# Hybrid transformer: feed-forward, gated mixer, dilated and forgetting attention over 256 tokens

A Trainium2 kernel in Tile, and a series of changes to it. Each change is traced through the code, then its result is given.

The kernel keeps `x` (256 tokens by 1024) in SBUF and runs feed-forward, mixer, dilated-attention and forgetting-attention stages over it. Weights stream in as slabs and are split into a high and a low `F32R` part, and each product adds three matmuls into a PSUM bank; `self.rings` hands out the eight banks by role. In `dilated`, two banded groups and one full group are worked through in halves of eight heads, and the attention steps `T`, `SC`, `U`, `V`, `R` are queued in jobs with `post`, and at most one job runs per `tick` between the slabs of the next projection. Tile derives the semaphores from reads and writes of tiles and banks, and while `self.pe.on` is set, `InOrder` also chains all PE instructions in program order.

## The inputs

The reference program's inputs, by name, type and shape:

~~~text
x: float32 [1, 256, 1024]
positions: int32 [1, 256]
ffn1_norm: float32 [2, 1024]
ffn1_w1: float32 [2, 1024, 5632]
ffn1_w2: float32 [2, 2816, 1024]
mix_norm: float32 [2, 1024]
w_in: float32 [2, 1024, 5792]
b_in: float32 [2, 5792]
lru_conv_w: float32 [2, 4, 512]
lru_conv_b: float32 [2, 512]
lru_w_gate: float32 [2, 8, 64, 128]
lru_b_gate: float32 [2, 8, 128]
lru_lambda: float32 [2, 512]
lru_w_out: float32 [2, 512, 1024]
q_norm: float32 [2, 384]
w_uq: float32 [2, 384, 768]
kv_norm: float32 [2, 256]
w_ukv: float32 [2, 256, 1024]
mla_w_o: float32 [2, 512, 1024]
conv_dw_w: float32 [2, 31, 512]
conv_dw_b: float32 [2, 512]
conv_ln_g: float32 [2, 512]
conv_ln_b: float32 [2, 512]
conv_w_out: float32 [2, 512, 1024]
conv_b_out: float32 [2, 1024]
w_out: float32 [2, 1024, 1024]
ffn2_norm: float32 [2, 1024]
ffn2_w1: float32 [2, 1024, 5632]
ffn2_w2: float32 [2, 2816, 1024]
final_norm: float32 [1024]
a_norm_2: float32 [1, 1024]
a_w_in_2: float32 [1, 1024, 9216]
a_w_out_2: float32 [1, 1024, 1024]
b_norm_2: float32 [1, 1024]
b_w_in_2: float32 [1, 1024, 3088]
b_f_2: float32 [1, 16]
b_w_out_2: float32 [1, 1024, 1024]
ffn_norm_2: float32 [2, 1024]
ffn_w_gu_2: float32 [2, 1024, 5632]
ffn_w_down_2: float32 [2, 2816, 1024]
final_norm_2: float32 [1024]
~~~

## The kernel

This version passes the check below. Parts that the changes do not touch are left out, as marked.

~~~python
import itertools
import math
from contextlib import ExitStack, nullcontext
import numpy as np
import concourse.bass as bass
import concourse.tile as tile
from concourse import mybir
from concourse.masks import make_identity
F32 = mybir.dt.float32
F32R = mybir.dt.float32r
BF16 = mybir.dt.bfloat16
I32 = mybir.dt.int32
AF = mybir.ActivationFunctionType
OP = mybir.AluOpType
AX = mybir.AxisListType
S = 256
D = 1024
NL = 2
DFF = 2816
LRU = 512
QR, KVR, ROPE, NOPE, VD = 384, 256, 32, 64, 64
MH = 8
CC = 512
CW = 31
NH = 16
HD = 64
NEG = -1e30
EPS = 1e-6
COLS = 1024
WARM = 2
ORDER = ("rb glu:0 conv4:0 glu:1 latent conv4:1 lt gelu:0 pump:43 gelu:1 k:0 q:0 rk q:1 rq pump:6 lg:0 narrow "
         "gB:0 lg:1 k:1 pump:5 lg:2 lg:3 h:0 lru pump:14 gB:1 gA:0 h:1 h:2 h:3 gA:1 yB:0 yA:0 gC:0 yB:1 "
         "pump:52 cn cv yA:1 co gC:1 yC:0 yC:1")
def _span(a, b, w):
    return [(c, min(w, b - c)) for c in range(a, b, w)]
def _ffn_chunks():
    out = []
    for c, w in _span(0, DFF, 512):
        out += [(c, w), (DFF + c, w)]
    return out
# ... lines 41 to 48 left out
def _dil_chunks():
    out = []
    for g in (1, 2, 0):
        for hf in range(2):
            for t in range(3):
                out.append((g * 3072 + t * 1024 + hf * 512, 512))
    return out
def _fox_chunks():
    out = []
    for hf in range(2):
        for t in range(3):
            out.append((t * 1024 + hf * 512, 512))
    return out + [(3072, 16)]
WSPEC = {
# ... lines 63 to 80 left out
def _kgroups(name, w):
    kt = WSPEC[name][0] // 128
    n = max(1, min(kt, COLS // w))
    return [(k, min(n, kt - k)) for k in range(0, kt, n)]
def _offset(name, layer, chunk, k0):
    K, chunks = WSPEC[name]
    off = layer * K * sum(w for _, w in chunks)
    off += K * sum(w for _, w in chunks[:chunk])
    return off + 128 * k0 * chunks[chunk][1]
def _pack_weight(name, W):
    K, chunks = WSPEC[name]
    out = []
    for l in range(W.shape[0]):
        V = W[l].reshape(K // 128, 128, W.shape[2])
# ... lines 95 to 98 left out
_VECS = [("ffn1_norm", 8), ("mix_norm", 8), ("ffn2_norm", 8), ("bA", 8), ("bC", 8), ("lcw", 16),
         ("lcb", 4), ("bgr", 4), ("bgi", 4), ("lam", 4), ("dww", 4 * CW), ("dwb", 4), ("lng", 4),
         ("lnb", 4), ("qn", 3), ("kvn", 2)]
_VCOL = {}
# ... lines 103 to 110 left out
NV = _n
def _col(v):
    return np.asarray(v).reshape(-1, 128).T
# ... lines 114 to 133 left out
def _constants():
    t = np.arange(128)[:, None]
    s = np.arange(128)[None, :]
    masks = np.zeros((128, 4, 3, 128), np.float32)
    causal = s <= t
    for g, blocks in enumerate([
# ... lines 140 to 143 left out
        for i, ok in enumerate(blocks):
            masks[:, g, i] = np.where(ok, 0.0, NEG)
    f32 = np.float32
    f1 = np.power(f32(10000.0), -(np.arange(0, ROPE, 2, dtype=f32) / f32(ROPE)))
# ... lines 148 to 151 left out
    pos = [n, (n % 64) * 4 + n // 64, (n % 16) * 16 + n // 16]
    pos = np.stack([q.reshape(2, 128)[i] for q in pos for i in range(2)], axis=1).astype(f32)
    misc = np.concatenate([np.tile(freq, (128, 1)), pos, tri], axis=1)
    return masks.reshape(128, 4 * 384), np.ascontiguousarray(misc.astype(f32))
FM_AT = 56
TM_AT = {256: 8}
RINGS = {
# ... lines 159 to 161 left out
    "pipe": {"m": (0, 1), "q": (2, 3, 6), "s": (4, 5), "o": (7,)},
}
class InOrder:
    def __init__(self, tc):
        self.tc, self.last, self.on = tc, None, False
    def _next(self, ins):
        if self.on:
            self.tc.add_manual_dep(ins.ins, self.last.ins.name,
                                   mybir.DependencyInfo(mybir.DependencyClass.NoSync, mybir.DependencyReason.DATA),
                                   reason="in order")
        self.last = ins
    def matmul(self, *args, **kw):
        self._next(self.tc.nc.tensor.matmul(*args, **kw))
    def transpose(self, *args, **kw):
        self._next(self.tc.nc.tensor.transpose(*args, **kw))
class Pool:
    LINE = 256
    def __init__(self, pool, rest=None):
        self.pool, self.rest = pool, rest
    def tile(self, shape, dtype, name, **kw):
        n = math.prod(shape[1:])
        size = mybir.dt.size(dtype)
        if self.rest is not None and dtype is not F32R:
            return self.rest.tile(list(shape), dtype, name=name, **kw)
        per = self.LINE // size
        if n % per == 0:
            return self.pool.tile(list(shape), dtype, name=name, **kw)
        flat = self.pool.tile([shape[0], -(-n // per) * per], dtype, name=name, **kw)[:, :n]
        if len(shape) == 2:
            return flat
        names = "abcd"[:len(shape) - 1]
        return flat.rearrange(f"p ({' '.join(names)}) -> p {' '.join(names)}", **dict(zip(names, shape[1:])))
class K:
    def __init__(self, ctx, tc, A):
        self.ctx, self.tc, self.nc, self.A = ctx, tc, tc.nc, A
        self.n = 0
        P = lambda n, b=1, **k: Pool(ctx.enter_context(tc.tile_pool(name=n, bufs=b, **k)))
        self.const = P("const")
        self.const.pool.tile([128, 32], F32, name="lead")
        self.xp = P("xp")
        self.wp = P("wp", 3)
        self.sp = ctx.enter_context(tc.tile_pool(name="sp", bufs=2))
        self.sp.tile([128, 48], F32, name="lead2", bufs=1)
        pp = P("pp", space=bass.MemoryType.PSUM)
        self.bank = pp.tile([128, 8, 512], F32, name="bank")
        self.psum("wide")
        self.slabs = 0
        self.pe = InOrder(tc)
        self.now, self.jobs = 0, []
        self.splits = []
    def psum(self, mode):
        self.rings = RINGS[mode]
        self.used = dict.fromkeys(self.rings, 0)
    def ring(self, role):
        if role not in self.rings:
            role = "q"
        r = self.rings[role]
        self.used[role] += 1
        return r[(self.used[role] - 1) % len(r)]
    def mm(self):
        return self.bank[:, self.ring("m"), :]
    def mm2(self):
        i = self.ring("M")
        return self.bank[:, i:i + 2, :S]
    def pt(self, role="q"):
        return self.bank[:, self.ring(role), :]
    def scoped(self, tag):
        es = ExitStack()
        self.n += 1
        p = Pool(*(es.enter_context(self.tc.tile_pool(name=f"{tag}{self.n}{end}", bufs=1)) for end in ("r", "")))
        return es, p
    def vec(self, name, l):
        c, w = _VCOL[name, l]
        return self.cvec[:, c:c + w]
    def row(self, dst, ap, off, n):
        self.nc.sync.dma_start(dst, bass.AP(tensor=ap.tensor, offset=ap.offset + off, ap=[[0, 128], [1, n]]))
    def consts(self):
        nc, A, c = self.nc, self.A, self.const
        self.x = self.xp.tile([128, 2, D], F32, name="x")
        self.ident = c.tile([128, 128], F32, name="ident")
        make_identity(nc, self.ident)
        self.cvec = c.tile([128, NV], F32, name="cvec")
        with self.tc.high_priority():
# ... lines 245 to 248 left out
        self.XH = self.xp.tile([128, 8, S], F32R, name="XH")
        self.XL = self.xp.tile([128, 8, S], F32R, name="XL")
        self.half = c.tile([128, 4], F32, name="half")
        for i, v in enumerate((-0.5, 0.5, 0.5, 1.0)):
            nc.vector.memset(self.half[:, i:i + 1], v)
        self.identb = c.tile([128, 128], BF16, name="identb")
        self.masks = c.tile([128, 4, 384], BF16, name="masks")
        self.misc = c.tile([128, 30 + 128], F32, name="misc")
        self.tri = self.misc[:, 30:]
        self.ones = c.tile([128, 128], F32, name="ones")
        self.cos = c.tile([128, 2, 40], F32, name="cos")
        self.sin = c.tile([128, 2, 40], F32, name="sin")
        for _ in range(WARM):
            p = self.pt()
            for i in range(4):
                self.pe.matmul(p[:, 128 * i:128 * i + 128], self.ident, self.ident, start=True, stop=True)
    def consts2(self, bufs):
        nc, A = self.nc, self.A
        nc.gpsimd.dma_start(self.misc, A["misc"])
        nc.vector.tensor_copy(self.identb, self.ident)
        nc.vector.memset(self.ones, 1.0)
        es, p = self.scoped("cst")
        for i in range(2):
            m = bufs[1 + i][:, :768]
            nc.gpsimd.dma_start(m, A["masks"][:, 768 * i:768 * i + 768])
            nc.gpsimd.dma_start(self.masks[:, 2 * i:2 * i + 2].rearrange("p a b -> p (a b)"), m)
        pi = p.tile([128, 2], I32, name="pi")
        nc.gpsimd.dma_start(pi, A["positions"].rearrange("o (t p) -> p (o t)", p=128))
        pf = p.tile([128, 2], F32, name="pf")
        nc.vector.tensor_copy(pf, pi)
        ang, k, r = (bufs[0][:, 80 * i:80 * i + 80].rearrange("p (t c) -> p t c", t=2) for i in range(3))
        for t in range(2):
            nc.vector.tensor_scalar(ang[:, t, :16], self.misc[:, :16], pf[:, t:t + 1], None, op0=OP.mult)
            for g in range(3):
                nc.vector.tensor_scalar(ang[:, t, 16 + 8 * g:24 + 8 * g], self.misc[:, 16:24],
                                        self.misc[:, 24 + 2 * g + t:25 + 2 * g + t], None, op0=OP.mult)
        magic = 12582912.0
        nc.vector.tensor_scalar(k, ang, 1.0 / (2 * math.pi), magic, op0=OP.mult, op1=OP.add)
        nc.vector.tensor_scalar(k, k, magic, None, op0=OP.subtract)
        c1 = 6.28125
        c2 = float((np.float32(2 * math.pi - c1).view(np.uint32) & np.uint32(0xFFFFF000)).view(np.float32))
        c3 = float(np.float32(2 * math.pi - c1 - c2))
        src = ang
        for c in (c1, c2, c3):
            nc.vector.scalar_tensor_tensor(r, k, -c, src, op0=OP.mult, op1=OP.add)
            src = r
        pi32 = float(np.nextafter(np.float32(math.pi), np.float32(0)))
        nc.vector.tensor_scalar(r, r, pi32, -pi32, op0=OP.min, op1=OP.max)
        nc.scalar.activation(self.sin, r, AF.Sin)
        nc.vector.scalar_tensor_tensor(k, r, -1.0, r, op0=OP.mult, op1=OP.max)
        nc.vector.tensor_scalar(k, k, -1.0, math.pi / 2, op0=OP.mult, op1=OP.add)
        nc.scalar.activation(self.cos, k, AF.Sin)
        es.close()
    def slab(self, name, l, chunk, k0, n, at=0):
# ... lines 303 to 306 left out
        with self.tc.high_priority():
            raw = self.wp.tile([128, COLS], F32, name="raw", bufs=5)
            H, L = (self.wp.tile([128, COLS + 64], F32R, name=n, bufs=3)[:, at:] for n in "HL")
# ... lines 310 to 319 left out
        return v(H), v(L)
    def post(self, delay, job):
        self.jobs.append((self.now + delay, job))
    def tick(self):
        self.now += 1
        if self.jobs and self.jobs[0][0] <= self.now:
            self.jobs.pop(0)[1]()
    def tm(self, name, l, chunks, XH, XL):
# ... lines 328 to 331 left out
        for (k0, n), ci in itertools.product(_kgroups(name, ws[0]), range(len(chunks))):
            H, L = self.slab(name, l, chunks[ci], k0, n, TM_AT.get(ws[ci], 0))
# ... lines 334 to 344 left out
    def fm(self, name, l, chunks, XH, XL):
# ... lines 346 to 348 left out
        for k0, n in _kgroups(name, 256):
            for chunk, p in zip(chunks, ps):
                H, L = self.slab(name, l, chunk, k0, n, FM_AT)
# ... lines 352 to 358 left out
        return ps
    def transpose_split(self, src, k0, n, OH, OL, ko, gain=None, const=None, dil=1):
        nc = self.nc
        for k in range(0, n, 2):
# ... lines 363 to 385 left out
    def pow_rs(self, out, ms):
        n = ms.shape[-1]
        self.nc.gpsimd.tensor_tensor(out, ms, self.half[:, 0:1].to_broadcast([128, n]), op=OP.pow)
    def norm_scale(self, t):
        nc, x = self.nc, self.x
        ss = self.sp.tile([128, 2], F32, name="ss1")
        ms = self.sp.tile([128, 1], F32, name="ms1")
        r = self.sp.tile([128, 1], F32, name="r1")
        for h in range(2):
            scr = self.sp.tile([128, 512], F32, name="scr", bufs=1)
# ... lines 396 to 400 left out
    def norm(self, gain):
        nc, x = self.nc, self.x
        ss = self.sp.tile([128, 2, 2], F32, name="ss")
        ms = self.sp.tile([128, 2], F32, name="ms")
        r = self.sp.tile([128, 2], F32, name="r")
        first = not self.splits
        def square(t, h):
            scr = self.sp.tile([128, 512], F32, name="scr", bufs=1)
            nc.scalar.activation(scr, x[:, t, 512 * h:512 * h + 512], AF.Square, accum_out=ss[:, t, h:h + 1])
        for h in range(2):
            self.transpose_split(x, 4 * h, 4, self.XH, self.XL, 4 * h, gain=gain)
            for t in () if first else range(2):
                square(t, h)
        with self.tc.issue_after(self.splits[7][0].ins) if first else nullcontext():
            for h, t in itertools.product(range(2 if first else 0), range(2)):
                square(t, h)
        nc.vector.tensor_add(ms, ss[:, :, 0], ss[:, :, 1])
        nc.vector.tensor_scalar(ms, ms, 1.0 / D, EPS, op0=OP.mult, op1=OP.add)
        self.pow_rs(r, ms)
        return r
    def norm_twice(self, row, g1, g2, dil):
        nc, x = self.nc, self.x
        es, p = self.scoped("twice")
        gb = p.tile([128, D], F32, name="gb")
        self.row(gb, self.A[row], 0, D)
        gain = self.sp.tile([128, 8], F32, name="gain2", bufs=1)
        nc.vector.tensor_mul(gain, g1, g2)
        ss = self.sp.tile([128, 2, 2, 2], F32, name="ss2", bufs=1)
        ms = self.sp.tile([128, 2, 2], F32, name="ms2", bufs=1)
        r = self.sp.tile([128, 2, 2], F32, name="r2", bufs=1)
        rr = self.sp.tile([128, 2], F32, name="rr", bufs=1)
        for h in range(2):
            self.transpose_split(x, 4 * h, 4, self.XH, self.XL, 4 * h, gain=gain, dil=dil)
            for i in range(2):
                for t in range(2):
                    xs = x[:, t, 512 * h:512 * h + 512]
                    scr = self.sp.tile([128, 512], F32, name="scr", bufs=1)
                    if i:
                        nc.vector.tensor_mul(xs, xs, gb[:, 512 * h:512 * h + 512])
                    nc.scalar.activation(scr, xs, AF.Square, accum_out=ss[:, i, t, h:h + 1])
        nc.vector.tensor_add(ms, ss[:, :, :, 0], ss[:, :, :, 1])
        nc.vector.tensor_scalar(ms[:, 0], ms[:, 0], 1.0 / D, EPS, op0=OP.mult, op1=OP.add)
        self.pow_rs(r[:, 0], ms[:, 0])
        for _ in range(2):
            nc.vector.tensor_mul(ms[:, 1], ms[:, 1], r[:, 0])
        nc.vector.tensor_scalar(ms[:, 1], ms[:, 1], 1.0 / D, EPS, op0=OP.mult, op1=OP.add)
        self.pow_rs(r[:, 1], ms[:, 1])
        nc.vector.tensor_mul(rr, r[:, 0], r[:, 1])
        es.close()
        def scale_x(one):
            rx = self.sp.tile([128, 2], F32, name="rx", bufs=1)
            nc.vector.tensor_scalar(rx, r[:, 0], one, None, op0=OP.mult)
            for t in range(2):
                nc.scalar.activation(x[:, t, :], x[:, t, :], AF.Copy, scale=rx[:, t:t + 1])
        return rr, scale_x
    def ffn(self, gain, w1, w2, l, scale, aside=None):
        nc, x = self.nc, self.x
        self.psum("wide")
        es, p = self.scoped("ffn")
        with self.tc.high_priority() if aside is not None else nullcontext():
            r = self.norm(gain)
        HH, HL = (p.tile([128, 22, S], F32R, name=n) for n in ("HH", "HL"))
        hb = [p.tile([128, 2, 512], F32, name=f"h{i}") for i in range(2)]
        tb = [p.tile([128, 2, 512], F32, name=f"t{i}") for i in range(2)]
        late = []
        for c in range(6):
            w = min(512, DFF - 512 * c)
            if c == 0:
                pg, pu = self.tm(w1, l, [0, 1], self.XH, self.XL)
            else:
                pg, = self.tm(w1, l, [2 * c], self.XH, self.XL)
                if late:
# ... lines 473 to 475 left out
            for t in range(2):
                nc.scalar.activation(tt[:, t, :w], pg[t], AF.Silu, scale=r[:, t:t + 1])
                nc.vector.scalar_tensor_tensor(h[:, t, :w], pu[t], r[:, t:t + 1], tt[:, t, :w], op0=OP.mult, op1=OP.mult)
            late.append(lambda c=c, h=h, w=w: self.transpose_split(h, 0, w // 128, HH, HL, 4 * c))
        for f in late:
            f()
        for c in range(2):
            ps, = self.tm(w2, l, [c], HH, HL)
            for t in range(2):
                xs = x[:, t, 512 * c:512 * c + 512]
                nc.vector.scalar_tensor_tensor(xs, ps[t], scale, xs, op0=OP.mult, op1=OP.add)
            if c == 0 and aside is not None:
                aside([p.tile([128, 2, 512], F32, name=n).rearrange("p t c -> p (t c)") for n in ("h0", "h1", "t1")])
        es.close()
    def log1p_exp(self, p, e, n, tag):
        nc = self.nc
        z = p.tile([128, n], F32, name=tag + "z")
        z2 = p.tile([128, n], F32, name=tag + "y")
        q = p.tile([128, n], F32, name=tag + "q")
# ... lines 495 to 503 left out
        return q
    def rope(self, tmp, dst, src, n, c0, w):
        nc = self.nc
        m = 2 * n * w
        tmp = [tmp[:, m * i:m * i + m].rearrange("p (t n w) -> p t n w", t=2, n=n) for i in range(4)]
        shape = [128, 2, n, w]
        cs = self.cos[:, :, None, c0:c0 + w].to_broadcast(shape)
        sn = self.sin[:, :, None, c0:c0 + w].to_broadcast(shape)
        x1, x2 = src[:, :, :, :w], src[:, :, :, w:2 * w]
        nc.vector.tensor_mul(tmp[0], x1, cs)
        nc.vector.tensor_mul(tmp[1], x2, sn)
        nc.vector.tensor_mul(tmp[2], x2, cs)
        nc.vector.tensor_mul(tmp[3], x1, sn)
        nc.vector.tensor_sub(dst[:, :, :, :w], tmp[0], tmp[1])
        nc.vector.tensor_add(dst[:, :, :, w:2 * w], tmp[2], tmp[3])
    def attend(self, ap, qk, mask, v, nm, den, o, act, local):
# ... lines 520 to 525 left out
        def product(t, a, b, k, **flags):
            self.pe.matmul(sc[:, 128 * a:128 * b], qk[:, 128 * t:128 * t + 128],
                             qk[:, 256 + 128 * k:256 + 128 * (k + b - a)], **flags)
# ... lines 529 to 534 left out
        P = ap.tile([128, 384], F32, name="P", bufs=2 if act else 3)[:, :128 * n]
# ... lines 536 to 541 left out
        PT = ap.tile([128, 384], F32, name="PT", bufs=2 if act else 3)[:, :128 * n]
# ... lines 543 to 546 left out
    def heads(self, ap, which, q, k, w, mask, v, store, act=False, local=False, stats=None):
        nc = self.nc
        for h in which:
            ops = []
            if w == 64:
# ... lines 552 to 556 left out
                qk = ap.tile([128, 512], F32, name="qk", bufs=2)
                nc.scalar.copy(qk, p)
                ops = [qk[0:64, :], qk[64:128, :]]
            else:
                for j in range(2):
# ... lines 562 to 566 left out
                    qk = ap.tile([128, 512], F32, name="qk", bufs=2)
                    nc.scalar.copy(qk[:w, :], p[:w, :])
                    ops.append(qk[:w, :])
            if stats is None:
                nm = ap.tile([128, 2, 2], F32, name="nm", bufs=3)
                den = ap.tile([128, 2, 2], F32, name="den", bufs=3)
# ... lines 573 to 579 left out
    def normalized(self, ap, OH, OL, ko):
        nc = self.nc
        def store(h, o, nm, den):
            rd = ap.tile([128, 2, 2], F32, name="rd", bufs=2)
            O = ap.tile([128, 2, 2, HD], F32, name="O", bufs=2)
            nc.vector.reciprocal(rd, den)
            nc.vector.tensor_mul(O, o, rd[:, :, :, None].to_broadcast([128, 2, 2, HD]))
            self.transpose_split(O.rearrange("p t h d -> p t (h d)"), 0, 1, OH, OL, ko + h // 2)
        return store
    def bcast(self, dst, r):
        nc = self.nc
        p = self.pt()[:, :S]
        for t in range(2):
            self.pe.matmul(p[:, 128 * t:128 * t + 128], r[:, t:t + 1].to_broadcast([128, 128]), self.ident,
                             start=True, stop=True)
        nc.scalar.copy(dst, p)
    def mixer(self, l):
# ... lines 597 to 599 left out
        V = lambda n: self.vec(n, l)
        r = self.norm(V("mix_norm"))
        XH, XL = self.XH, self.XL
        bB = p.tile([128, 672], F32, name="bB")
        self.row(bB, A["b_in"], l * 5792 + 1024, 672)
        wg = p.tile([128, 4, 2, 128], F32, name="wg")
        nc.sync.dma_start(wg.rearrange("p a b c -> p (a b c)"), A["wgate"][l])
        cpad = p.tile([128, 4, 30 + S], F32, name="cpad")
        xpad = p.tile([128, 4, 3 + S], F32, name="xpad")
        nc.vector.memset(cpad[:, :, 0:30], 0.0)
        nc.vector.memset(xpad[:, :, 0:3], 0.0)
        hv = p.tile([128, 24], F32, name="hv")
# ... lines 612 to 617 left out
        la = p.tile([128, 4, 4], F32, name="la")
# ... lines 619 to 626 left out
        pb = p.tile([128, 2, 672], F32, name="pb")
        rb = p.tile([128, S], F32, name="rb")
        rb2 = rb[:, None, :].to_broadcast([128, 2, S])
        ss = p.tile([128, 2, 2], F32, name="ssb")
        rr = p.tile([128, 2, 2], F32, name="rrb")
        rqs = p.tile([128, 2], F32, name="rqs")
        cs = p.tile([128, 4, S], F32, name="cs")
        cs2 = cs.rearrange("p c s -> p (c s)")
        sq = cs2[:, :QR]
        fr = p.tile([128, 10, S], F32R, name="fr")
        cqH, cqL, ckH, ckL = fr[:, 0:3], fr[:, 3:6], fr[:, 6:8], fr[:, 8:10]
        acc = p.tile([128, 4, S], F32, name="acc")
        ta = p.tile([128, 2, S], F32, name="ta")
        tb = p.tile([128, 2, S], F32, name="tb")
        xa = p.tile([128, 4, S], F32, name="xa")
        gel = p.tile([128, 4, S], F32, name="gel")
        gz = p.tile([128, 2, S], F32, name="gz")
        q = p.tile([128, 2, MH, 96], F32, name="q")
        kf = p.tile([128, 2, MH, 96], F32, name="kf")
        v = p.tile([128, 2, MH, VD], F32, name="v")
        kr = cs2[:, 512:512 + 2 * ROPE].rearrange("p (t n w) -> p t n w", t=2, n=1)
        oH = p.tile([128, 4, S], F32R, name="oH")
        oL = p.tile([128, 4, S], F32R, name="oL")
        at4 = p.tile([128, 4, S], F32, name="at4")
        it4 = p.tile([128, 4, S], F32, name="it4")
        yaH, yaL = fr[:, 0:4], fr[:, 4:8]
        ycH = p.tile([128, 4, S], F32R, name="ycH")
        ycL = p.tile([128, 4, S], F32R, name="ycL")
        gt = [p.tile([128, 2, D], F32, name=f"gt{i}") for i in range(2)]
        M = gt[0]
# ... lines 657 to 673 left out
        def latent_t():
            self.transpose_split(pb, 0, 3, cqH, cqL, 0, gain=V("qn"))
            self.transpose_split(pb, 3, 2, ckH, ckL, 0, gain=V("kvn"))
# ... lines 677 to 708 left out
        def queries(c):
            ps, = self.tm("w_uq", l, [c], cqH, cqL)
            for t in range(2):
                nc.scalar.activation(q[:, t, 4 * c:4 * c + 4, :].rearrange("p h d -> p (h d)"), ps[t], AF.Copy, scale=rqs[:, t:t + 1])
        def keys(c):
            ps, = self.tm("w_ukv", l, [c], ckH, ckL)
            for t in range(2):
                pv = ps[t].rearrange("p (h d) -> p h d", h=4)
                nc.scalar.activation(kf[:, t, 4 * c:4 * c + 4, :NOPE], pv[:, :, :NOPE], AF.Copy, scale=rr[:, 1, t:t + 1])
                nc.scalar.activation(v[:, t, 4 * c:4 * c + 4, :], pv[:, :, NOPE:], AF.Copy, scale=rr[:, 1, t:t + 1])
        def rope_q():
            self.rope(cs2, q[:, :, :, NOPE:], q[:, :, :, NOPE:], MH, 0, 16)
        def rope_k():
            self.rope(sq, kr, pb[:, :, None, QR + KVR:], 1, 0, 16)
            nc.vector.tensor_copy(kf[:, :, :, NOPE:], kr.to_broadcast([128, 2, MH, ROPE]))
        def lru_gate(c):
# ... lines 725 to 727 left out
            rt = p.tile([128, S], F32, name="rt", bufs=1)
# ... lines 729 to 745 left out
        def pump(n):
            for c, tap in taps[:n]:
                nc.vector.scalar_tensor_tensor(acc[:, c], cpad[:, c, tap:tap + S], dww[:, tap, c:c + 1], acc[:, c],
                                               op0=OP.mult, op1=OP.add)
            del taps[:n]
        mean = rb
        def conv_norm():
            pm = self.pt()[:, :S]
            for c in range(4):
                self.pe.matmul(pm, self.ones, acc[:, c], start=c == 0, stop=c == 3)
            nc.scalar.activation(mean, pm, AF.Copy, scale=1.0 / CC)
            nc.vector.tensor_sub(acc, acc, mean[:, None, :].to_broadcast([128, 4, S]))
            nc.scalar.activation(cs, acc, AF.Square)
        rl = p.tile([128, 2], F32, name="rl")
# ... lines 760 to 776 left out
        def gate(b, i, n):
            j = (1, 0, 2)[i]
            if n == 0:
                bg[0] = p.tile([128, D], F32, name="bg", bufs=1)
# ... lines 781 to 786 left out
            nc.scalar.activation(g[:, :, ns], g[:, :, ns], AF.Tanh, scale=0.5)
        def combine(name, b, YH, YL, n, bias=None):
            g = gt[b]
            ns = slice(512 * n, 512 * n + 512)
# ... lines 791 to 800 left out
        def combine_c(n):
            if n == 0:
                bg[1] = p.tile([128, D], F32, name="bg", bufs=1)
                self.row(bg[1], A["conv_b_out"], l * D, D)
            combine("conv_w_out", 1, ycH, ycL, n, bias=bg[1])
# ... lines 806 to 831 left out
    def final_gain(self, name):
        self.fin = self.scoped("fin")
        p = self.fin[1]
        self.gain = p.tile([128, D], F32, name="g")
        self.xg = p.tile([128, 2, D], F32, name="xg")
        self.row(self.gain, self.A[name], 0, D)
# ... lines 838 to 853 left out
    def qkv(self, p, name, c0, r, r8, w, X=None, scales=None, after_q=None, each=None):
        nc = self.nc
        q = p.tile([128, 2, 8, w], F32, name="q", bufs=2)
        k = p.tile([128, 2, 8, w], F32, name="k", bufs=2)
        v = p.tile([128, 2, 8, HD], F32, name="v", bufs=2)
# ... lines 859 to 870 left out
    def dilated(self):
# ... lines 872 to 874 left out
        XN = [p.tile([128, 8, S], F32R, name=f"XN{i}") for i in range(2)]
        XP = [p.tile([128, 8, S], F32R, name=f"XP{i}") for i in range(2)]
        rows = p.tile([128, 3, S], F32, name="rows")
        rg = p.tile([128, 3, 2], F32, name="rg")
        r8 = p.tile([128, 3, 2], F32, name="r8")
        one = p.tile([128, 1], F32, name="one")
        def scales():
# ... lines 882 to 893 left out
            nc.vector.tensor_scalar(one, r8[:, 2, 0:1], 1.0, 1.0, op0=OP.min, op1=OP.max)
        def copy(i, dst, src):
            if i:
                nc.vector.tensor_scalar(dst, src, one, None, op0=OP.mult)
            else:
                nc.scalar.activation(dst, src, AF.Copy, scale=one)
        def reorder():
            for i, X in enumerate((self.XH, self.XL)):
                for h in range(2):
                    hs = slice(4 * h, 4 * h + 4)
                    copy(i, XN[i][:, hs].rearrange("p k (i c) -> p k i c", c=4),
                         X[:, hs].bitcast(F32).rearrange("p k (c i) -> p k i c", c=4))
                    copy(i, XP[i][:, hs].rearrange("p k (c i) -> p k c i", c=16),
                         XN[i][:, hs].bitcast(F32).rearrange("p k (i c) -> p k c i", c=16))
            scale_x(one)
        W = 8 * HD + 16
        dram = es.enter_context(self.tc.tile_pool(name="dram", bufs=2, space=bass.MemoryType.DRAM))
        NM = [{0: p.tile([128, 2, 8], F32, name=f"NM{hf}")} for hf in range(2)]
        DN = [{0: p.tile([128, 2, 8], F32, name=f"DN{hf}")} for hf in range(2)]
        Y = {}
        OH, OL = XP
        def front(q, k, qk, h):
            pb = self.pt()
            for i, src in enumerate((q, k)):
                for t in range(2):
                    self.pe.transpose(pb[:, 256 * i + 128 * t:256 * i + 128 * t + 128],
                                      src[:, t, h:h + 2, :].rearrange("p h d -> p (h d)"), self.ident)
            nc.scalar.copy(qk, pb)
        def banded(g, dil, hf, q, k):
            X = p.tile([128, 2, W], F32, name="X", bufs=2)
            Xv = X[:, :, :8 * HD].rearrange("p t (h d) -> p t h d", h=8)
            nm, den = X[:, :, 8 * HD:8 * HD + 8], X[:, :, 8 * HD + 8:]
            qk, P, PT = {}, {}, {}
            def T(i):
                qk[i] = [p.tile([128, 512], F32, name="qk", bufs=4) for _ in range(2)]
                for j in range(2):
                    front(q, k, qk[i][j], 4 * i + 2 * j)
            def SC(i):
                P[i] = p.tile([128, 2, 2, 2, 128], F32, name="P", bufs=2)
                sc = [self.pt("s") for _ in range(2)]
                for e in range(2):
                    self.pe.matmul(sc[e], self.identb, self.masks[:, 1 + g, None, :256].to_broadcast([128, 2, 256]),
                                   start=True, stop=False)
                    sc[e] = sc[e].rearrange("p (j t c) -> p j t c", j=2, t=2)
                for j in range(2):
                    for t in range(2):
                        for e in range(2):
                            w = qk[i][j][64 * e:64 * e + 64]
                            self.pe.matmul(sc[e][:, j, t], w[:, 128 * t:128 * t + 128], w[:, 256 + 128 * t:384 + 128 * t],
                                           start=False, stop=j == t == 1)
                for e in range(2):
                    hs = slice(4 * i + e, 4 * i + 4, 2)
                    nc.vector.tensor_reduce(nm[:, :, hs].rearrange("p t h -> p h t"), sc[e], axis=AX.X, op=OP.max, negate=True)
                    for j in range(2):
                        for t in range(2):
                            h = 4 * i + 2 * j + e
                            nc.scalar.activation(P[i][:, e, j, t], sc[e][:, j, t], AF.Exp, bias=nm[:, t, h:h + 1],
                                                 accum_out=den[:, t, h:h + 1])
            def U(i):
                PT[i] = p.tile([128, 2, 2, 2, 128], F32, name="PT", bufs=2)
                for e in range(2):
                    tp = self.pt().rearrange("p (j t c) -> p j t c", j=2, t=2)
                    for j in range(2):
                        for t in range(2):
                            self.pe.transpose(tp[:, j, t], P[i][:, e, j, t], self.ident)
                    nc.vector.tensor_copy(PT[i][:, e], tp)
            def V(i, v):
                o = self.pt("o").rearrange("p (t h d) -> p t h d", t=2, h=4)
                for j in range(2):
                    for e in range(2):
                        for t in range(2):
                            self.pe.matmul(o[:, t, 2 * j + e, :], PT[i][:, e, j, t], v[:, t, 4 * i + 2 * j + e, :], start=True, stop=True)
                nc.scalar.copy(Xv[:, :, 4 * i:4 * i + 4, :], o)
            def leave():
                T = dram.tile([S, W], F32, name=f"T{g}")
                c = dil // 2
                for t in range(2):
                    nc.gpsimd.dma_start(T.rearrange("(i c) w -> c i w", c=dil)[c * t:c * t + c], X[:, t, :])
                y = p.tile([128, 2, W], F32, name=f"Y{g}", bufs=2)
                nc.gpsimd.dma_start(y, T.rearrange("(t p) w -> p t w", p=128))
                Y[g, hf] = y[:, :, :8 * HD].rearrange("p t (h d) -> p t h d", h=8)
                NM[hf][g] = y[:, :, 8 * HD:8 * HD + 8]
                DN[hf][g] = y[:, :, 8 * HD + 8:]
            early = [lambda: T(0), lambda: (T(1), SC(0)), lambda: (U(0), SC(1))]
            return early, lambda v: [lambda: (V(0, v), U(1)), lambda: (V(1, v), leave())]
        def full(hf, q, k):
            nm, den = NM[hf][0], DN[hf][0]
            qk, P, PT, O = {}, {}, {}, {}
            spans = ((1, 0, 2, 0), (0, 2, 3, 0))
            keys = (0, 1, 0)
            def T(i):
                qk[i] = p.tile([128, 512], F32, name="qk", bufs=4)
                front(q, k, qk[i], 2 * i)
            def SC(i):
                P[i] = p.tile([128, 2, 2, 2, 128], F32, name="P", bufs=2).rearrange("p a b c d -> p (a b c d)")[:, :768].rearrange("p (h c) -> p h c", h=2)
                sc = [self.pt("s")[:, :384] for _ in range(2)]
                for e in range(2):
                    self.pe.matmul(sc[e], self.identb, self.masks[:, 1], start=True, stop=False)
                for t, a, b, c in spans:
                    for e in range(2):
                        w = qk[i][64 * e:64 * e + 64]
                        self.pe.matmul(sc[e][:, 128 * a:128 * b], w[:, 128 * t:128 * t + 128],
                                       w[:, 256 + 128 * c:256 + 128 * (c + b - a)], start=False, stop=b == 3)
                for e in range(2):
                    h = 2 * i + e
                    for t, a, b, c in spans:
                        nc.vector.tensor_reduce(nm[:, t, h:h + 1], sc[e][:, 128 * a:128 * b], axis=AX.X, op=OP.max, negate=True)
                        nc.scalar.activation(P[i][:, e, 128 * a:128 * b], sc[e][:, 128 * a:128 * b], AF.Exp, bias=nm[:, t, h:h + 1],
                                             accum_out=den[:, t, h:h + 1])
            def U(i):
                PT[i] = p.tile([128, 2, 2, 2, 128], F32, name="PT", bufs=2).rearrange("p a b c d -> p (a b c d)")[:, :768].rearrange("p (h c) -> p h c", h=2)
                for e in range(2):
                    tp = self.pt()[:, :384]
                    for b in range(3):
                        self.pe.transpose(tp[:, 128 * b:128 * b + 128], P[i][:, e, 128 * b:128 * b + 128], self.ident)
                    nc.vector.tensor_copy(PT[i][:, e], tp)
            def V(i, v):
                o = self.bank[:, 7, 256 * (i % 2):256 * (i % 2) + 256].rearrange("p (t h d) -> p t h d", t=2, h=2)
                for e in range(2):
                    for t, a, b, c in spans:
                        for n in range(a, b):
                            self.pe.matmul(o[:, t, e, :], PT[i][:, e, 128 * n:128 * n + 128], v[:, keys[n], 2 * i + e, :],
                                           start=n == a, stop=n == b - 1)
                hs = slice(2 * i, 2 * i + 2)
                N, Dn = NM[hf], DN[hf]
                m = p.tile([128, 2, 2], F32, name="m", bufs=2)
                w = p.tile([128, 3, 2, 2], F32, name="w", bufs=2)
                d = p.tile([128, 3, 2, 2], F32, name="d", bufs=2)
                nc.vector.tensor_tensor(m, N[0][:, :, hs], N[1][:, :, hs], op=OP.min)
                nc.vector.tensor_tensor(m, m, N[2][:, :, hs], op=OP.min)
                for g in range(3):
                    nc.vector.tensor_sub(w[:, g], m, N[g][:, :, hs])
                nc.scalar.activation(w, w, AF.Exp)
                for g in range(3):
                    nc.vector.tensor_mul(d[:, g], w[:, g], Dn[g][:, :, hs])
                nc.vector.tensor_add(m, d[:, 0], d[:, 1])
                nc.vector.tensor_add(m, m, d[:, 2])
                nc.vector.reciprocal(m, m)
                nc.vector.tensor_mul(w, w, m[:, None].to_broadcast([128, 3, 2, 2]))
                Os = [p.tile([128, 2, 2, HD], F32, name=f"O{g}", bufs=2 if g else 3) for g in range(3)]
                for g in (1, 2, 0):
                    src = Y[g, hf][:, :, hs, :] if g else o
                    nc.vector.tensor_mul(Os[g], src, w[:, g, :, :, None].to_broadcast([128, 2, 2, HD]))
                nc.vector.tensor_add(Os[1], Os[1], Os[2])
                nc.vector.tensor_add(Os[0], Os[0], Os[1])
                O[i] = Os[0].rearrange("p t h d -> p t (h d)")
            def R(i):
                pb = self.bank[:, 4:6, 384:512]
                for t in range(2):
                    self.pe.transpose(pb[:, t], O[i][:, t], self.ident)
                h, lo = (z[:, 4 * hf + i].rearrange("p (t s) -> p t s", t=2) for z in (OH, OL))
                nc.scalar.copy(h, pb)
                nc.vector.tensor_sub(lo, pb, h.bitcast(F32))
            early = [lambda: T(0), lambda: (T(1), SC(0)), lambda: (U(0), T(2), SC(1))]
            return early, lambda v: [lambda: (V(0, v), U(1), T(3), SC(2)), lambda: (V(1, v), U(2), SC(3)),
                                     lambda: (V(2, v), R(0), U(3)), lambda: (V(3, v), R(1)), lambda: R(2), lambda: R(3)]
        for gi, (g, dil) in enumerate(((1, 4), (2, 16), (0, 1))):
            for hf in range(2):
                rest = []
                def each(i, a, q, k, v, g=g, dil=dil, hf=hf, gi=gi, rest=rest):
                    if i < 2:
                        rt = p.tile([128, 512], F32, name="rt", bufs=2)
                        self.rope(rt, a, a, 8, 16 + 8 * g, 8)
                    if i == 0 and gi == hf == 0:
                        self.pe.on = True
                    if i == 1:
                        early, late = banded(g, dil, hf, q, k) if g else full(hf, q, k)
                        rest.append(late)
                        for n, job in enumerate(early):
                            self.post(3 + n, job)
                    if i == 2:
                        if gi == hf == 0:
                            self.psum("pipe")
                        for job in rest[0](v):
                            self.post(2, job)
                self.qkv(p, "a_w_in_2", 6 * gi + 3 * hf, rg[:, g], r8[:, g], HD, X=(XN, None, XP)[g], each=each,
                         **({} if gi or hf else {"scales": scales, "after_q": reorder}))
        name = "a_w_out_2"
        def add(c, ps):
            for t in range(2):
                xs = self.x[:, t, 512 * c:512 * c + 512]
                nc.vector.tensor_add(xs, ps[t], xs)
        def slab_products(c, k0, ps, a, z):
            H, L = self.slab(name, 0, c, k0, 2)
            for k in range(2):
                for t in range(2):
                    xh, xl = (Z[:, k0 + k, 128 * t:128 * t + 128] for Z in (OH, OL))
                    self.pe.matmul(ps[t], xh, H[:, k, :], start=a and k == 0, stop=False)
                    self.pe.matmul(ps[t], xh, L[:, k, :], start=False, stop=False)
                    self.pe.matmul(ps[t], xl, H[:, k, :], start=False, stop=z and k == 1)
        for c in range(2):
            ps = [self.bank[:, t] for t in range(2)]
            for k0 in (0, 2):
                slab_products(c, k0, ps, k0 == 0, k0 == 2)
                if k0 == 2:
                    add(c, ps)
                self.tick()
        acc = [[self.bank[:, 2 * c + t] for t in range(2)] for c in range(2)]
        for k0 in (4, 6):
            for c in range(2):
                slab_products(c, k0, acc[c], k0 == 4, k0 == 6)
                if k0 == 6:
                    add(c, acc[c])
                self.tick()
        assert not self.jobs
        self.pe.on = False
        es.close()
    def fox(self):
# ... lines 1102 to 1105 left out
        r8 = p.tile([128, 2], F32, name="r8")
        nc.vector.tensor_scalar(r8, r, HD ** -0.5, None, op0=OP.mult)
        bf = p.tile([128, NH], F32, name="bf")
        self.row(bf, self.A["b_f_2"], 0, NH)
        cum = p.tile([128, 2, NH], F32, name="cum")
        z = p.tile([128, 2, NH], F32, name="z")
        def forget():
            e = p.tile([128, 2, NH], F32, name="e")
            ps, = self.tm("b_w_in_2", 0, [6], self.XH, self.XL)
            for t in range(2):
                nc.vector.scalar_tensor_tensor(z[:, t], ps[t], r[:, t:t + 1], bf, op0=OP.mult, op1=OP.add)
            nc.vector.scalar_tensor_tensor(e, z, -1.0, z, op0=OP.mult, op1=OP.max)
            nc.scalar.activation(e, e, AF.Exp, scale=-1.0)
            l1p = self.log1p_exp(p, e.rearrange("p t h -> p (t h)"), 2 * NH, "lf")
            nc.vector.scalar_tensor_tensor(z, z, 0.0, l1p.rearrange("p (t h) -> p t h", t=2), op0=OP.min, op1=OP.subtract)
        def running():
            pc = self.pt()[:, :2 * NH].rearrange("p (t h) -> p t h", t=2)
            self.pe.matmul(pc[:, 0], self.tri, z[:, 0], start=True, stop=True)
            self.pe.matmul(pc[:, 1], self.ones, z[:, 0], start=True, stop=False)
            self.pe.matmul(pc[:, 1], self.tri, z[:, 1], start=False, stop=True)
            nc.vector.tensor_copy(cum, pc)
        OH = p.tile([128, 8, S], F32R, name="OH")
        OL = p.tile([128, 8, S], F32R, name="OL")
# ... lines 1129 to 1141 left out
STAGES = ("f1", "mix", "f2") * 2 + ("dil", "g0", "fox", "g1", "n2")
def body(tc, A, stages=STAGES):
    with ExitStack() as ctx:
# ... lines 1145 to 1147 left out
        if stages[0] != "f1":
            with tc.tile_pool(name="setup", bufs=1) as p:
                p = Pool(p)
                k.consts2([p.tile([128, 1024], F32, name=f"s{i}") for i in range(3)])
# ... lines 1152 to 1184 left out
def kernel(**inputs):
# ... lines 1186 to 1189 left out
    A = {n: nc.dram_tensor("in_" + n, a.shape, mybir.dt.from_np(a.dtype), kind="ExternalInput").ap()
         for n, a in arrays.items()}
    A["out"] = nc.dram_tensor("out_0", (1, S, D), F32, kind="ExternalOutput").ap()
# ... lines 1193 to 1197 left out
~~~

## The check

Each version is built for the chip and then run in the instruction-level simulator with its race detector on. The run must end, and the outputs must be finite and agree with the reference within bounds. A version can fail by a data race (a PSUM bank conflict among them), a semaphore race, a deadlock, NaN or inf, wrong values, a read of memory that it has not written, or a refusal by the build. The simulator fills memory that was never written with NaN and refuses most reads of bytes that still belong to an earlier tile. Tile gives a tile its slot at its first write; tiles of one tag take their slots in the order in which the code first writes them, while other ready work may be reordered; a deadlock over slots is found when the kernel is built.

## Change 1, to the kernel above

This one passes the check and is taken as given; a later change starts from it.

~~~diff
--- before.py
+++ after.py
@@ -27,7 +27,7 @@
 NEG = -1e30
 EPS = 1e-6
 COLS = 1024
-WARM = 2
+WARM = 3
 ORDER = ("rb glu:0 conv4:0 glu:1 latent conv4:1 lt gelu:0 pump:43 gelu:1 k:0 q:0 rk q:1 rq pump:6 lg:0 narrow "
          "gB:0 lg:1 k:1 pump:5 lg:2 lg:3 h:0 lru pump:14 gB:1 gA:0 h:1 h:2 h:3 gA:1 yB:0 yA:0 gC:0 yB:1 "
          "pump:52 cn cv yA:1 co gC:1 yC:0 yC:1")
@@ -159,7 +159,7 @@
     "last": {"m": (4, 5, 6, 7), "q": (3, 0, 1, 2)},
     "wide": {"m": (0, 1, 2, 3), "M": (0, 2), "q": (4, 5, 6, 7)},
     "heads": {"m": (0, 1, 2), "q": (3, 4, 5, 6, 7)},
-    "pipe": {"m": (0, 1), "q": (2, 3, 6), "s": (4, 5), "o": (7,)},
+    "pipe": {"m": (0, 1, 2), "q": (3, 6), "s": (4, 5), "o": (7,)},
 }
 class InOrder:
     def __init__(self, tc):
@@ -262,6 +262,7 @@
             p = self.pt()
             for i in range(4):
                 self.pe.matmul(p[:, 128 * i:128 * i + 128], self.ident, self.ident, start=True, stop=True)
+                self.pe.on = True
     def consts2(self, bufs):
         nc, A = self.nc, self.A
         nc.gpsimd.dma_start(self.misc, A["misc"])
@@ -459,6 +460,7 @@
         es, p = self.scoped("ffn")
         with self.tc.high_priority() if aside is not None else nullcontext():
             r = self.norm(gain)
+        self.pe.on = False
         HH, HL = (p.tile([128, 22, S], F32R, name=n) for n in ("HH", "HL"))
         hb = [p.tile([128, 2, 512], F32, name=f"h{i}") for i in range(2)]
         tb = [p.tile([128, 2, 512], F32, name=f"t{i}") for i in range(2)]
@@ -943,12 +945,13 @@
                                            start=False, stop=j == t == 1)
                 for e in range(2):
                     hs = slice(4 * i + e, 4 * i + 4, 2)
-                    nc.vector.tensor_reduce(nm[:, :, hs].rearrange("p t h -> p h t"), sc[e], axis=AX.X, op=OP.max, negate=True)
-                    for j in range(2):
-                        for t in range(2):
-                            h = 4 * i + 2 * j + e
-                            nc.scalar.activation(P[i][:, e, j, t], sc[e][:, j, t], AF.Exp, bias=nm[:, t, h:h + 1],
-                                                 accum_out=den[:, t, h:h + 1])
+                    top = nm[:, :, hs].rearrange("p t h -> p h t")
+                    nc.vector.tensor_reduce(top, sc[e], axis=AX.X, op=OP.max, negate=True)
+                    nc.vector.tensor_add(P[i][:, e], sc[e], top[:, :, :, None].to_broadcast([128, 2, 2, 128]))
+                    nc.scalar.activation(P[i][:, e], P[i][:, e], AF.Exp)
+                for e in range(2):
+                    hs = slice(4 * i + e, 4 * i + 4, 2)
+                    nc.vector.tensor_reduce(den[:, :, hs].rearrange("p t h -> p h t"), P[i][:, e], axis=AX.X, op=OP.add)
             def U(i):
                 PT[i] = p.tile([128, 2, 2, 2, 128], F32, name="PT", bufs=2)
                 for e in range(2):
@@ -1032,9 +1035,9 @@
                 nc.vector.tensor_mul(w, w, m[:, None].to_broadcast([128, 3, 2, 2]))
                 Os = [p.tile([128, 2, 2, HD], F32, name=f"O{g}", bufs=2 if g else 3) for g in range(3)]
                 for g in (1, 2, 0):
-                    src = Y[g, hf][:, :, hs, :] if g else o
-                    nc.vector.tensor_mul(Os[g], src, w[:, g, :, :, None].to_broadcast([128, 2, 2, HD]))
-                nc.vector.tensor_add(Os[1], Os[1], Os[2])
+                    src, eng = (Y[g, hf][:, :, hs, :], nc.gpsimd) if g else (o, nc.vector)
+                    eng.tensor_mul(Os[g], src, w[:, g, :, :, None].to_broadcast([128, 2, 2, HD]))
+                nc.gpsimd.tensor_add(Os[1], Os[1], Os[2])
                 nc.vector.tensor_add(Os[0], Os[0], Os[1])
                 O[i] = Os[0].rearrange("p t h d -> p t (h d)")
             def R(i):
@@ -1044,8 +1047,8 @@
                 h, lo = (z[:, 4 * hf + i].rearrange("p (t s) -> p t s", t=2) for z in (OH, OL))
                 nc.scalar.copy(h, pb)
                 nc.vector.tensor_sub(lo, pb, h.bitcast(F32))
-            early = [lambda: T(0), lambda: (T(1), SC(0)), lambda: (U(0), T(2), SC(1))]
-            return early, lambda v: [lambda: (V(0, v), U(1), T(3), SC(2)), lambda: (V(1, v), U(2), SC(3)),
+            early = [lambda: T(0), lambda: (T(1), SC(0)), lambda: (U(0), SC(1), T(2))]
+            return early, lambda v: [lambda: (V(0, v), U(1), SC(2), T(3)), lambda: (V(1, v), U(2), SC(3)),
                                      lambda: (V(2, v), R(0), U(3)), lambda: (V(3, v), R(1)), lambda: R(2), lambda: R(3)]
         for gi, (g, dil) in enumerate(((1, 4), (2, 16), (0, 1))):
             for hf in range(2):
@@ -1054,13 +1057,12 @@
                     if i < 2:
                         rt = p.tile([128, 512], F32, name="rt", bufs=2)
                         self.rope(rt, a, a, 8, 16 + 8 * g, 8)
-                    if i == 0 and gi == hf == 0:
+                    if i == 1:
                         self.pe.on = True
-                    if i == 1:
                         early, late = banded(g, dil, hf, q, k) if g else full(hf, q, k)
                         rest.append(late)
                         for n, job in enumerate(early):
-                            self.post(3 + n, job)
+                            self.post((3 if gi or hf else 5) + n, job)
                     if i == 2:
                         if gi == hf == 0:
                             self.psum("pipe")
@@ -1082,13 +1084,13 @@
                     self.pe.matmul(ps[t], xh, L[:, k, :], start=False, stop=False)
                     self.pe.matmul(ps[t], xl, H[:, k, :], start=False, stop=z and k == 1)
         for c in range(2):
-            ps = [self.bank[:, t] for t in range(2)]
+            ps = [self.bank[:, b] for b in ((0, 1), (2, 0))[c]]
             for k0 in (0, 2):
                 slab_products(c, k0, ps, k0 == 0, k0 == 2)
                 if k0 == 2:
                     add(c, ps)
                 self.tick()
-        acc = [[self.bank[:, 2 * c + t] for t in range(2)] for c in range(2)]
+        acc = [[self.bank[:, b] for b in bs] for bs in ((1, 3), (2, 0))]
         for k0 in (4, 6):
             for c in range(2):
                 slab_products(c, k0, acc[c], k0 == 4, k0 == 6)
~~~

## Change 2, to the kernel above

~~~diff
--- before.py
+++ after.py
@@ -930,33 +930,30 @@
                     front(q, k, qk[i][j], 4 * i + 2 * j)
             def SC(i):
                 P[i] = p.tile([128, 2, 2, 2, 128], F32, name="P", bufs=2)
-                sc = [self.pt("s") for _ in range(2)]
-                for e in range(2):
-                    self.pe.matmul(sc[e], self.identb, self.masks[:, 1 + g, None, :256].to_broadcast([128, 2, 256]),
+                for j in range(2):
+                    sc = self.pt("s")
+                    self.pe.matmul(sc, self.identb, self.masks[:, 1 + g, None, :256].to_broadcast([128, 2, 256]),
                                    start=True, stop=False)
-                    sc[e] = sc[e].rearrange("p (j t c) -> p j t c", j=2, t=2)
-                for j in range(2):
-                    for t in range(2):
-                        for e in range(2):
-                            w = qk[i][j][64 * e:64 * e + 64]
-                            self.pe.matmul(sc[e][:, j, t], w[:, 128 * t:128 * t + 128], w[:, 256 + 128 * t:384 + 128 * t],
-                                           start=False, stop=j == t == 1)
-                for e in range(2):
-                    hs = slice(4 * i + e, 4 * i + 4, 2)
-                    nc.vector.tensor_reduce(nm[:, :, hs].rearrange("p t h -> p h t"), sc[e], axis=AX.X, op=OP.max, negate=True)
-                    for j in range(2):
+                    sc = sc.rearrange("p (h t c) -> p h t c", h=2, t=2)
+                    for e in range(2):
+                        w = qk[i][j][64 * e:64 * e + 64]
                         for t in range(2):
-                            h = 4 * i + 2 * j + e
-                            nc.scalar.activation(P[i][:, e, j, t], sc[e][:, j, t], AF.Exp, bias=nm[:, t, h:h + 1],
-                                                 accum_out=den[:, t, h:h + 1])
+                            self.pe.matmul(sc[:, e, t], w[:, 128 * t:128 * t + 128], w[:, 256 + 128 * t:384 + 128 * t],
+                                           start=False, stop=e == t == 1)
+                    h = 4 * i + 2 * j
+                    nc.vector.tensor_reduce(nm[:, :, h:h + 2].rearrange("p t h -> p h t"), sc, axis=AX.X, op=OP.max, negate=True)
+                    for e in range(2):
+                        for t in range(2):
+                            nc.scalar.activation(P[i][:, j, e, t], sc[:, e, t], AF.Exp, bias=nm[:, t, h + e:h + e + 1],
+                                                 accum_out=den[:, t, h + e:h + e + 1])
             def U(i):
                 PT[i] = p.tile([128, 2, 2, 2, 128], F32, name="PT", bufs=2)
-                for e in range(2):
-                    tp = self.pt().rearrange("p (j t c) -> p j t c", j=2, t=2)
-                    for j in range(2):
+                for j in range(2):
+                    tp = self.pt().rearrange("p (h t c) -> p h t c", h=2, t=2)
+                    for e in range(2):
                         for t in range(2):
-                            self.pe.transpose(tp[:, j, t], P[i][:, e, j, t], self.ident)
-                    nc.vector.tensor_copy(PT[i][:, e], tp)
+                            self.pe.transpose(tp[:, e, t], P[i][:, j, e, t], self.ident)
+                    nc.vector.tensor_copy(PT[i][:, j], tp)
             def V(i, v):
                 o = self.pt("o").rearrange("p (t h d) -> p t h d", t=2, h=4)
                 for j in range(2):
~~~

The change regroups the banded scores by `j` instead of `e`, so `SC` fills one bank per head pair and `P[i]` and `PT[i]` are written with `j` before `e`. Two things are to be checked: whether matmuls on the two 64-partition halves of `qk` may share one `sc` bank, and whether `V` reads each `PT[i]` block in the order in which `U` wrote it.

`sc = self.pt("s")` is now one 512-column bank for pair `j`. The stationary operand is cut from `qk[i][j][64 * e:64 * e + 64]`, so it starts at partition 0 for `e` = 0 and at 64 for `e` = 1: two row tiles of the array. Each matmul writes 128 output partitions. (e, t) = (0, 1) fills columns 128:256, and the next PE instruction, (1, 0), fills columns 256:384 of the same bank.

Both are on PE, and `InOrder` adds only a `NoSync` edge, so no wait stands between them. The Trainium skill ("PSUM — Partial Sum Buffer") states that different row tiles cannot access one bank at the same time and that software must synchronise them; disjoint columns do not help. The two writes race, and a chip would collide too.

The second place is also broken. `U` stores `PT[i]` as (j, e, t), while `V` still reads `PT[i][:, e, j, t]`, so heads 4i+1 and 4i+2 exchange weights. `SC` runs before `V`, and values are compared only after the run, so the race is met first.

Verdict: it fails with a data race.

Result: the version failed with a data race.

~~~text
PsumBankConflict: PSUM bank conflict (core 0): PE WRITE(bank_72) and the earlier PE WRITE(bank_72) both use PSUM bank 5, partitions 0-31, and nothing orders them: the earlier instruction is PE instruction #6306 and engine PE is only synchronized with PE instructions through #6278. PSUM collision: two Tensor Engine matmuls from different row tiles (stationary operands at SBUF partitions 0 and 64, tiling mode 64x128) write the same PSUM bank quadrant (partitions 0-127 and 0-127) without ordering. The PE array runs different row tiles of one tiling mode concurrently; on trn2 this is NRT error 1004 (PSUM_COLLISION) at 4 or more fp32 columns per matmul and silently wrong sums at 1-2 columns. Order the two with a semaphore wait, or put them on different banks. (neuron-cc's scheduler fences such pairs, in a pass concourse does not run; Tile serializes the accesses to each PSUM bank.)
[cut]
~~~

## Change 3, on top of change 1

~~~diff
--- before.py
+++ after.py
@@ -1047,8 +1047,8 @@
                 h, lo = (z[:, 4 * hf + i].rearrange("p (t s) -> p t s", t=2) for z in (OH, OL))
                 nc.scalar.copy(h, pb)
                 nc.vector.tensor_sub(lo, pb, h.bitcast(F32))
-            early = [lambda: T(0), lambda: (T(1), SC(0)), lambda: (U(0), SC(1), T(2))]
-            return early, lambda v: [lambda: (V(0, v), U(1), SC(2), T(3)), lambda: (V(1, v), U(2), SC(3)),
+            early = [lambda: T(0), lambda: (T(1), SC(0)), lambda: (U(0), T(2), SC(1))]
+            return early, lambda v: [lambda: (V(0, v), U(1), T(3), SC(2)), lambda: (V(1, v), U(2), SC(3)),
                                      lambda: (V(2, v), R(0), U(3)), lambda: (V(3, v), R(1)), lambda: R(2), lambda: R(3)]
         for gi, (g, dil) in enumerate(((1, 4), (2, 16), (0, 1))):
             for hf in range(2):
~~~

The change swaps two pairs of calls in the job lists of `full`, so that `T(2)` precedes `SC(1)` and `T(3)` precedes `SC(2)`. Two things are to be checked: whether each `qk` slot that `T(2)` and `T(3)` take is freed by PE work ordered before them, and whether the copies out of banks 3 and 6 can finish before those banks are rewritten.

The tag `qk` has four slots, and `T(0)` to `T(3)` of one half take one each, so `T(2)` and `T(3)` inherit tiles made four earlier. For `hf` = 1 those are the previous half's `qk[2]` and `qk[3]`, read by its `SC(2)` and `SC(3)`. For `hf` = 0 they are the two tiles of the last banded `T(1)`, read by that `SC(1)`. `tick` pops jobs in order, so all these matmuls precede in the PE chain, and `nc.scalar.copy(qk, pb)` needs no later PE work.

`U(0)` takes both banks of (3, 6), and `T(2)` returns to the first, which waits for `tensor_copy` into `PT[0]`. `PT` has two slots, and the one for `PT[0]` was last read by a `V` of the previous half. `U(1)` then needs `U(0)`'s second copy and `T(2)`'s copy; `T(3)` needs the first copy into `PT[1]`, whose slot an earlier `V` also released. The copies that `T(2)` and `U(1)` need do not wait for the displaced `SC(1)`. The copy into `PT[1]` that `T(3)` needs does, through `P[1]`, but `SC(1)` stands before `U(1)` in the chain. None of them waits for `SC(2)`, so the chain has no circle.

Verdict: it passes the check.

Result: the version passed the check.

## Change 4, to the kernel above

~~~diff
--- before.py
+++ after.py
@@ -962,7 +962,7 @@
                 for j in range(2):
                     for e in range(2):
                         for t in range(2):
-                            self.pe.matmul(o[:, t, 2 * j + e, :], PT[i][:, e, j, t], v[:, t, 4 * i + 2 * j + e, :], start=True, stop=True)
+                            self.pe.matmul(o[:, t, 2 * j + e, :], PT[i][:, j, e, t], v[:, t, 4 * i + 2 * j + e, :], start=True, stop=True)
                 nc.scalar.copy(Xv[:, :, 4 * i:4 * i + 4, :], o)
             def leave():
                 T = dram.tile([S, W], F32, name=f"T{g}")
@@ -986,19 +986,17 @@
                 front(q, k, qk[i], 2 * i)
             def SC(i):
                 P[i] = p.tile([128, 2, 2, 2, 128], F32, name="P", bufs=2).rearrange("p a b c d -> p (a b c d)")[:, :768].rearrange("p (h c) -> p h c", h=2)
-                sc = [self.pt("s")[:, :384] for _ in range(2)]
                 for e in range(2):
-                    self.pe.matmul(sc[e], self.identb, self.masks[:, 1], start=True, stop=False)
-                for t, a, b, c in spans:
-                    for e in range(2):
-                        w = qk[i][64 * e:64 * e + 64]
-                        self.pe.matmul(sc[e][:, 128 * a:128 * b], w[:, 128 * t:128 * t + 128],
+                    sc = self.pt("s")[:, :384]
+                    w = qk[i][64 * e:64 * e + 64]
+                    self.pe.matmul(sc, self.identb, self.masks[:, 1], start=True, stop=False)
+                    for t, a, b, c in spans:
+                        self.pe.matmul(sc[:, 128 * a:128 * b], w[:, 128 * t:128 * t + 128],
                                        w[:, 256 + 128 * c:256 + 128 * (c + b - a)], start=False, stop=b == 3)
-                for e in range(2):
                     h = 2 * i + e
                     for t, a, b, c in spans:
-                        nc.vector.tensor_reduce(nm[:, t, h:h + 1], sc[e][:, 128 * a:128 * b], axis=AX.X, op=OP.max, negate=True)
-                        nc.scalar.activation(P[i][:, e, 128 * a:128 * b], sc[e][:, 128 * a:128 * b], AF.Exp, bias=nm[:, t, h:h + 1],
+                        nc.vector.tensor_reduce(nm[:, t, h:h + 1], sc[:, 128 * a:128 * b], axis=AX.X, op=OP.max, negate=True)
+                        nc.scalar.activation(P[i][:, e, 128 * a:128 * b], sc[:, 128 * a:128 * b], AF.Exp, bias=nm[:, t, h:h + 1],
                                              accum_out=den[:, t, h:h + 1])
             def U(i):
                 PT[i] = p.tile([128, 2, 2, 2, 128], F32, name="PT", bufs=2).rearrange("p a b c d -> p (a b c d)")[:, :768].rearrange("p (h c) -> p h c", h=2)
~~~

The change makes the banded `V` index `PT[i]` with `j` before `e`, and makes the `SC` of `full` finish one head's scores, maxima and exponentials before starting the next. Two things are to be checked: whether each `PT[i]` block that `V` multiplies belongs to the head of its `v` slice, and whether each `sc` group in `full` starts with its mask and covers all of `spans`.

In the banded path, `U` transposes `P[i][:, e, j, t]` into `tp[:, j, t]` and copies it with `nc.vector.tensor_copy(PT[i][:, e], tp)`, so `PT[i]` is stored as (e, j, t) and its block belongs to head 4i+2j+e. `V` now multiplies `v[:, t, 4 * i + 2 * j + e, :]` by `PT[i][:, j, e, t]`, which holds head 4i+2e+j. For j = e the two agree. For (j, e) = (0, 1), the values of head 4i+1 meet the weights of head 4i+2, and (1, 0) does the reverse.

In `full`, each `e` takes its own `sc`, starts with the mask over 384 columns, then adds spans 0:256 and 256:384, the latter with `stop` since b == 3. Apart from the mask, each group is written from only one 64-partition half of `qk[i]`, so this part holds.

All `PT[i]` blocks are written, so nothing is NaN. But two of every four heads in groups 1 and 2 carry the wrong weights through `Xv`, `Y` and the merge in `full`, while `nm` and `den` stay with the right heads. The output values are wrong.

Verdict: it gives wrong values.

Result: the version gave wrong values.

~~~text
output 0 (1, 256, 1024): relative error 8.875e-01 (under 2e-2 is asked for); farthest at (0, 236, 455): 4.8104071617126465 for -7.047354698181152
~~~
